# A change to a kernel

A Trainium2 kernel in Tile for eight cores. Each change is traced through the code before it is run; then its result is given, and at the end why.

## The inputs

From the reference program:

~~~python
D_MODEL = 1024
BATCH = 1
SEQ = 256
DEPTH = 2
N_A_LAYERS = DEPTH // 2
N_B_LAYERS = DEPTH - N_A_LAYERS
PLE_DIM = 256
NORM_EPS = 1e-6
GDN_HEADS = 8
GDN_HEAD_DIM = 128
GDN_KEY_DIM = GDN_HEADS * GDN_HEAD_DIM
GDN_VALUE_DIM = GDN_HEADS * GDN_HEAD_DIM
GDN_CONV = 4
GDN_CHUNK = 64
GDN_QKV_DIM = 2 * GDN_KEY_DIM + GDN_VALUE_DIM
GDN_IN_DIM = GDN_QKV_DIM + GDN_VALUE_DIM + 2 * GDN_HEADS
SB_Q_HEADS = 16
SB_KV_HEADS = 4
SB_GROUP = SB_Q_HEADS // SB_KV_HEADS
SB_HEAD_DIM = 64
SB_BLOCK = 128
MOE_GROUPS = 4
MOE_EXPERTS_PER_GROUP = 8
MOE_N_EXPERTS = MOE_GROUPS * MOE_EXPERTS_PER_GROUP
MOE_TOP_K = 2
MOE_D_EXPERT = 256
kernel_name = "yoco_gdn_stickbreak_hmoe"
~~~

The reference program's inputs, by name, type and shape, before any split over the cores:

~~~text
x: bfloat16 [1, 256, 1024]
p: bfloat16 [2, 1, 256, 256]
attn_norm: bfloat16 [2, 1024]
moe_norm: bfloat16 [2, 1024]
ple_norm: bfloat16 [2, 1024]
gdn_w_in: bfloat16 [1, 1024, 4112]
gdn_conv: bfloat16 [1, 4, 3072]
gdn_a_log: bfloat16 [1, 8]
gdn_dt_bias: bfloat16 [1, 8]
gdn_o_norm: bfloat16 [1, 128]
gdn_w_out: bfloat16 [1, 1024, 1024]
kv_norm: bfloat16 [1024]
w_kv: bfloat16 [1024, 512]
sb_w_q: bfloat16 [1, 1024, 1024]
sb_w_out: bfloat16 [1, 1024, 1024]
moe_w_group: bfloat16 [2, 1024, 4]
moe_b_group: bfloat16 [2, 4]
moe_w_expert: bfloat16 [2, 1024, 32]
moe_b_expert: bfloat16 [2, 32]
moe_w_gate: bfloat16 [2, 4, 8, 1024, 256]
moe_w_up: bfloat16 [2, 4, 8, 1024, 256]
moe_w_down: bfloat16 [2, 4, 8, 256, 1024]
ple_w_gate: bfloat16 [2, 1024, 1024]
ple_w_proj: bfloat16 [2, 256, 1024]
final_norm: bfloat16 [1024]
~~~

## The kernel

This version passes the check below. Parts that the changes do not touch are left out, as marked.

~~~python
import math
import concourse.bass as bass
from concourse import mybir
from concourse.masks import make_identity
BF = mybir.dt.bfloat16
HF = mybir.dt.float16
F32 = mybir.dt.float32
I32 = mybir.dt.int32
AF = mybir.ActivationFunctionType
OP = mybir.AluOpType
AX = mybir.AxisListType
ET = mybir.EngineType
ALL = ("core_a", "core_b", "hbm")
GROUPS = [list(range(8))]
EPS = 1e-6
NEG = -30000.0
PAY = 130
SHIFT = 512.0
SLOTS = 32
def input_shard_spec():
    moe = (None, ("core_a", "core_b"), "hbm", None, None)
    col = (None, None, ALL)
# ... lines 23 to 37 left out
def kernel(tc, ins, outs):
    nc = tc.nc
    V, S, G, T, SY = nc.vector, nc.scalar, nc.gpsimd, nc.tensor, nc.sync
# ... lines 41 to 46 left out
    ):
        o_all = [A.tile([128, 8, 128], HF, name=f"o_all{a}") for a in range(2)]
        gd_pool = tc.sbuf_pool(name="gd", bufs=1)
        D = gd_pool.__enter__()
        def bank(dt=F32):
            n = 512 if dt == F32 else 1024
            return PS.tile([128, n], dt, name="bank", tag="bank", bufs=6)
        def acc_bank():
            return PS.tile([128, 512], F32, name="acc", tag="acc", bufs=2)
        x_sb = D.tile([128, 2, 1024], BF, name="x_sb")
# ... lines 57 to 60 left out
        sm1 = D.tile([8, 128], BF, name="sm1")
        S.dma_start(out=sm1[:], in_=ins["attn_norm"][0].rearrange("(k p) -> k p", p=128))
        w_in = D.tile([128, 4, 8, 128], BF, name="w_in")
        w_ab16 = D.tile([128, 8, 16], BF, name="w_ab16")
        S.dma_start(out=w_ab16[:], in_=wiv[:, :, 4096:4112])
        sc2 = D.tile([128, 2], BF, name="sc2")
# ... lines 67 to 70 left out
        def load_in(s):
            SY.dma_start(out=w_in[:, s, :, :], in_=wiv[:, :, bass.ds(pid * 128 + s * 1024, 128)])
        load_in(1)
        smc = D.tile([12, 128], BF, name="smc")
# ... lines 75 to 81 left out
        def rows(ap):
            return ap.rearrange("(p k) n -> p k n", k=8)
        w_gu = [W.tile([128, 4, 8, 2, 256], BF, name=f"w_gu{l}") for l in range(2)]
        w_d = [W.tile([128, 4, 2, 1024], BF, name=f"w_d{l}") for l in range(2)]
        def load_gu_half(l, j, i, h):
            SY.dma_start(
                out=w_gu[l][:, j, 4 * h : 4 * h + 4, i, :],
                in_=rows(ins[("moe_w_gate", "moe_w_up")[i]][l, 0, j])[:, 4 * h : 4 * h + 4, :],
            )
        def load_gu(l, js, parts=(0, 1)):
            for j in js:
                for i in parts:
                    SY.dma_start(
                        out=w_gu[l][:, j, :, i, :],
                        in_=rows(ins[("moe_w_gate", "moe_w_up")[i]][l, 0, j]),
                    )
        load_gu(0, (0,))
        sm2 = A.tile([4, 128], BF, name="sm2")
        SY.dma_start(out=sm2[0:2, :], in_=ins["moe_norm"][:, :])
        SY.dma_start(out=sm2[2:4, :], in_=ins["ple_norm"][:, :])
        onc = D.tile([128, 1], BF, name="onc")
        SY.dma_start(out=onc[:], in_=ins["gdn_o_norm"][0:1, :].rearrange("o p -> p o"))
        load_gu(0, (1,))
        gk = A.tile([128, 2, 8], BF, name="gk")
        SY.dma_start(out=gk[:, 0, :], in_=ins["attn_norm"][1].rearrange("(p k) -> p k", k=8))
        SY.dma_start(out=gk[:, 1, :], in_=ins["kv_norm"].rearrange("(p k) -> p k", k=8))
        wrg = [W.tile([128, 8, 4], BF, name=f"wrg{l}") for l in range(2)]
        wre = [W.tile([128, 8, 32], BF, name=f"wre{l}") for l in range(2)]
        wr = [W.tile([128, 8, 36], BF, name=f"wr{l}") for l in range(2)]
        b_r = A.tile([1, 2, 36], BF, name="b_r")
        fn_b = A.tile([128, 128], BF, name="fn_b")
        def load_router(l):
            SY.dma_start(out=wrg[l][:], in_=rows(ins["moe_w_group"][l]))
            SY.dma_start(out=wre[l][:], in_=rows(ins["moe_w_expert"][l]))
        def merge_router(l):
            V.tensor_copy(out=wr[l][:, :, 0:4], in_=wrg[l][:])
            V.tensor_copy(out=wr[l][:, :, 4:36], in_=wre[l][:])
# ... lines 119 to 122 left out
        w_go = W.tile([128, 8, 128], BF, name="w_go")
        SY.dma_start(out=w_go[:], in_=rows(ins["gdn_w_out"][0]))
        p_sb = A.tile([128, 2, 2, 256], BF, name="p_sb")
        w_pg = [W.tile([128, 8, 128], BF, name=f"w_pg{l}") for l in range(2)]
        w_pp = [W.tile([128, 2, 128], BF, name=f"w_pp{l}") for l in range(2)]
        w_q = W.tile([128, 8, 128], BF, name="w_q")
        w_kv = W.tile([128, 8, 2, 64], BF, name="w_kv")
        w_so = W.tile([128, 8, 128], BF, name="w_so")
        gate_t = A.tile([1, 16], F32, name="gate_t")
        ngate = [0]
        def gate(ap):
            i = ngate[0]
            ngate[0] += 1
            SY.dma_start(out=gate_t[0:1, i : i + 1], in_=ap)
        def load_d(l, fs):
            for f in fs:
                for j in range(4):
                    SY.dma_start(
                        out=w_d[l][:, j, f], in_=ins["moe_w_down"][l, 0, j, f * 128 : f * 128 + 128, :]
                    )
        def load_p(l):
            SY.dma_start(out=p_sb[:, l], in_=ins["p"][l, 0].rearrange("(a p) d -> p a d", p=128))
            SY.dma_start(out=w_pp[l][:], in_=ins["ple_w_proj"][l].rearrange("(k p) n -> p k n", p=128))
        def load_ple(l):
            SY.dma_start(out=w_pg[l][:], in_=rows(ins["ple_w_gate"][l]))
        def load_kv(i):
            kvv = rows(ins["w_kv"])
            pid2 = SY.snap((pid // 2) * 64)
            SY.dma_start(out=w_kv[:, :, i, :], in_=kvv[:, :, bass.ds(pid2 + 256 * i, 64)])
        load_gu(0, (3,))
        load_p(0)
        warm = A.tile([128, 512], HF, name="warm")
        V.memset(warm[:], 0.0)
        idf = A.tile([128, 128], F32, name="idf")
        make_identity(nc, idf[:])
        ones_f = A.tile([128, 128], F32, name="ones_f")
        V.memset(ones_f[:], 1.0)
        ones_h = A.tile([128, 128], HF, name="ones_h")
        V.memset(ones_h[:], 1.0)
        zeros_h = A.tile([128, 128], HF, name="zeros_h")
        V.memset(zeros_h[:], 0.0)
        idb = A.tile([128, 128], BF, name="idb")
        V.tensor_copy(out=idb[:], in_=idf[:])
        idh = A.tile([128, 128], HF, name="idh")
        V.tensor_copy(out=idh[:], in_=idf[:])
        mhalf = A.tile([128, 2], F32, name="mhalf")
        V.memset(mhalf[:], -0.5)
        half = A.tile([128, 2], F32, name="half")
        V.memset(half[:], 0.5)
        onest = A.tile([128, 1], F32, name="onest")
        V.memset(onest[:], 1.0)
        m3_up = A.tile([128, 384], HF, name="m3_up")
        m3_incl = D.tile([128, 384], HF, name="m3_incl")
        m3_out = D.tile([128, 384], HF, name="m3_out")
        m2_in = D.tile([128, 256], HF, name="m2_in")
        m_lo = D.tile([128, 128], HF, name="m_lo")
        for t in (m3_up, m3_incl, m3_out):
            V.memset(t[:, 128:256], 0.0)
        ones_b = A.tile([128, 128], BF, name="ones_b")
        V.memset(ones_b[:], 1.0)
        negones_h = A.tile([128, 128], HF, name="negones_h")
        V.memset(negones_h[:], -1.0)
        pid_v = V.partition_id()
        def select(dst, src, cmp, fill, cm, step, base=0):
            G.affine_select(
                out=dst,
                in_=src,
                pattern=[[step, 128]],
                compare_op=cmp,
                fill=fill,
                base=base,
                channel_multiplier=cm,
            )
        u_incl_f = D.tile([128, 128], F32, name="u_incl_f")
        select(u_incl_f[:], ones_f[:], OP.is_ge, 0.0, -1, 1)
        pre = {}
        for n in "qkv":
            pre[n] = D.tile([128, 259], HF, name="pre_" + n)
            G.memset(pre[n][:, 0:3], 0.0)
        bd_a = D.tile([128, 8, 16], HF, name="bd_a")
        bd_b = D.tile([128, 8, 16], HF, name="bd_b")
# ... lines 204 to 224 left out
        m_lo2 = D.tile([128, 128], HF, name="m_lo2")
        V.tensor_scalar(out=m_lo2[:], in0=m_lo[:], scalar1=NEG, scalar2=None, op0=OP.add)
        def evac(i, out_, in_):
            if i % 2 == 0:
                S.copy(out=out_, in_=in_)
            else:
                V.tensor_copy(out=out_, in_=in_)
        def dummy(n, w=512, dst=None):
            p = bank() if dst is None else dst
            for _ in range(n):
                T.matmul(p[:, 0:w], lhsT=warm[:, 0:128], rhs=warm[:, 0:w], start=True, stop=True)
        def row_bcast(dst_psum, col):
            for a in range(2):
                T.matmul(
                    dst_psum[:, a * 128 : a * 128 + 128],
                    lhsT=col[:, a : a + 1].broadcast_to([128, 128]),
                    rhs=idf[:],
                    is_transpose=True,
                    start=True,
                    stop=True,
                )
        dummy(5)
        ss0 = D.tile([128, 2], F32, name="ss0")
        junk = D.tile([128, 2, 1024], BF, name="junk")
# ... lines 249 to 262 left out
        g0 = D.tile([128, 8], F32, name="g0")
        V.tensor_copy(out=g0[:], in_=ps[:, 0:8])
# ... lines 265 to 270 left out
        ms0 = D.tile([128, 2], F32, name="ms0")
        rstd0 = D.tile([128, 2], F32, name="rstd0")
        xT = D.tile([128, 8, 256], HF, name="xT")
        def x_out(k):
            b_, i_ = where[k]
            src = psx[b_][:, i_ * 256 : i_ * 256 + 256]
            if b_ != 2:
                V.tensor_scalar(out=xT[:, k, :], in0=src, scalar1=g0[:, k : k + 1], scalar2=None, op0=OP.mult)
            else:
                S.activation(out=xT[:, k, :], in_=src, func=AF.Copy, scale=g0[:, k : k + 1])
        for k in (0, 1, 4, 2):
            x_out(k)
        V.tensor_scalar(out=ms0[:], in0=ss0[:], scalar1=1.0 / 1024, scalar2=EPS, op0=OP.mult, op1=OP.add)
# ... lines 284 to 286 left out
        scf = D.tile([128, 2], F32, name="scf")
        V.tensor_copy(out=scf[:], in_=sc2[:])
# ... lines 289 to 306 left out
        rrow0 = D.tile([128, 256], F32, name="rrow0")
        pj = {}
        def proj(s, ks=range(8)):
            if s not in pj:
                pj[s] = bank()
            for k in ks:
                T.matmul(pj[s][:, 0:256], lhsT=w_in[:, s, k, :], rhs=xT[:, k, :], start=k == 0, stop=k == 7)
        def proj_out(s, n):
            V.tensor_tensor(out=pre[n][:, 3:259], in0=pj[s][:, 0:256], in1=rrow0[:], op=OP.mult)
        ps = bank(BF)
        T.transpose(ps[:, 0:12], smc[:], idb[0:12, 0:12])
        gc = D.tile([128, 12], F32, name="gc")
        proj(1)
        nea = D.tile([128, 1], F32, name="nea")
# ... lines 321 to 323 left out
        u = D.tile([128, 2, 2], F32, name="u")
        rc = rstd0[:].unsqueeze(2)
        V.tensor_tensor(out=u[:, 0, :].unsqueeze(2), in0=pabv[:, :, bass.ds(pid_v, 1)], in1=rc, op=OP.mult)
# ... lines 327 to 334 left out
        V.tensor_scalar(out=u[:, 0, :], in0=u[:, 0, :], scalar1=scf[:, 1:2], scalar2=None, op0=OP.add)
        V.tensor_scalar(out=u[:, 1, :], in0=u[:, 1, :], scalar1=80.0, scalar2=None, op0=OP.min)
        V.tensor_copy(out=gc[:], in_=ps[:, 0:12])
        au = D.tile([128, 2], F32, name="au")
        S.activation(out=au[:], in_=u[:, 0, :], func=AF.Abs)
        S.activation(out=au[:], in_=au[:], func=AF.Exp, scale=-1.0)
        lu = D.tile([128, 2], F32, name="lu")
        S.activation(out=lu[:], in_=au[:], func=AF.Ln, bias=onest[:], scale=1.0)
        S.preload_act_table_set("exp_and_others")
        bi = D.tile([128, 2], F32, name="bi")
        S.activation(out=bi[:], in_=u[:, 1, :], func=AF.Exp)
        dg = D.tile([128, 12, 128], HF, name="dg")
        def diag(e, s, js=range(4)):
            for j in js:
                i = 4 * s + j
                e.tensor_scalar(out=dg[:, i, :], in0=idh[:], scalar1=gc[:, i : i + 1], scalar2=None, op0=OP.mult)
        def conv_fm(s, n):
            p = bank()
            for j in range(4):
                T.matmul(
                    p[:, 0:256], lhsT=dg[:, s * 4 + j, :], rhs=pre[n][:, j : j + 256], start=j == 0, stop=j == 3
                )
            return p
        def silu_th(p, name):
            th = D.tile([128, 256], F32, name=name + "_th")
            S.activation(out=th[:], in_=p[:, 0:256], func=AF.Tanh, scale=0.5)
            return th
        def silu_mul(th, p, name, dt):
            y = D.tile([128, 256], dt, name=name)
            V.scalar_tensor_tensor(out=y[:], in0=th[:], scalar=1.0, in1=p[:, 0:256], op0=OP.add, op1=OP.mult)
            return y
# ... lines 366 to 368 left out
        sp = D.tile([128, 2], F32, name="sp")
        V.scalar_tensor_tensor(out=sp[:], in0=u[:, 0, :], scalar=0.0, in1=lu[:], op0=OP.max, op1=OP.add)
        gst = D.tile([128, 2], F32, name="gst")
        V.tensor_scalar(out=gst[:], in0=sp[:], scalar1=nea[:], scalar2=-1.0, op0=OP.mult, op1=OP.mult)
# ... lines 373 to 380 left out
        cols = D.tile([128, 2, 2], F32, name="cols")
# ... lines 382 to 384 left out
        ksq = D.tile([128, 256], BF, name="ksq")
        V.tensor_copy(out=cols[:, 0, :], in_=pg[:, 0:2])
        V.tensor_scalar(out=cols[:, 1, :], in0=pg[:, 0:2], scalar1=-1.0, scalar2=None, op0=OP.mult)
        S.activation(out=ksq[:], in_=k2[:], func=AF.Square)
        V.tensor_scalar(out=bi[:], in0=bi[:], scalar1=-1.0, scalar2=-1.0, op0=OP.mult, op1=OP.add)
        def rowmat(dst, cs, masks):
            if masks is not None:
                T.matmul(dst, lhsT=idh[:], rhs=masks, start=True, stop=False)
            for i, c in enumerate(cs):
                T.matmul(
                    dst[:, i * 128 : i * 128 + 128],
                    lhsT=c.broadcast_to([128, 128]),
                    rhs=idf[:],
                    is_transpose=True,
                    start=False,
                    stop=i == len(cs) - 1,
                )
# ... lines 402 to 407 left out
        e_in = D.tile([128, 2, 128], F32, name="e_in")
# ... lines 409 to 412 left out
        e_out = D.tile([128, 384], F32, name="e_out")
# ... lines 414 to 418 left out
        s2 = D.tile([128, 2], F32, name="s2")
# ... lines 420 to 422 left out
        kn = D.tile([128, 2], F32, name="kn")
        V.tensor_scalar(out=kn[:], in0=psk[:, 0:2], scalar1=4 * EPS, scalar2=None, op0=OP.add)
        V.reciprocal(out=s2[:], in_=s2[:])
        kq = D.tile([128, 2], F32, name="kq")
        G.tensor_tensor(out=kq[:], in0=kn[:], in1=half[:], op=OP.pow)
        B = D.tile([128, 2, 2, 128], HF, name="B")
        T1 = D.tile([128, 2, 128], HF, name="T1")
# ... lines 430 to 442 left out
        u_strict = A.tile([128, 128], HF, name="u_strict")
        u_rank = A.tile([128, 128], HF, name="u_rank")
        select(u_strict[:], ones_h[:], OP.is_gt, 0.0, -1, 1)
        nl_incl = A.tile([128, 128], HF, name="nl_incl")
        select(nl_incl[:], negones_h[:], OP.is_ge, 0.0, 1, -1)
        iota_s = A.tile([128, 8, SLOTS], F32, name="iota_s")
# ... lines 449 to 455 left out
        B2 = D.tile([128, 2, 2, 128], HF, name="B2")
# ... lines 457 to 464 left out
        rs = D.tile([128, 2], F32, name="rs")
        V.scalar_tensor_tensor(out=rs[:], in0=kq[:], scalar=-0.5, in1=s2[:], op0=OP.mult, op1=OP.mult)
        B4 = D.tile([128, 2, 3, 128], HF, name="B4")
# ... lines 468 to 478 left out
        def conv_v(a):
            for j in range(4):
                T.matmul(
                    pv[:, a * 128 : a * 128 + 128],
                    lhsT=pre["v"][:, a * 128 + j : a * 128 + j + 128],
                    rhs=dg[:, 8 + j, :],
                    start=j == 0,
                    stop=j == 3,
                )
        C = D.tile([128, 2, 128], HF, name="C")
        YR = D.tile([128, 3, 128], HF, name="YR")
        eo = [e_out[:, i * 128 : i * 128 + 128] for i in range(3)]
        pgi = [pgk[:, i * 128 : i * 128 + 128] for i in range(3)]
        def l_out(dst, i):
            b = int(i > 0)
            V.scalar_tensor_tensor(
                out=dst, in0=pgi[i], scalar=s2[:, b : b + 1], in1=eo[i], op0=OP.mult, op1=OP.mult
            )
        l_out(C[:, 0], 0)
        l_out(C[:, 1], 2)
        B8 = D.tile([128, 2, 2, 128], HF, name="B8")
        p1 = [bank() for _ in range(2)]
        conv_v(0)
        for b in range(2):
            T.matmul(p1[b][:, 0:128], lhsT=B4[:, b, 1, :], rhs=B4[:, b, 0, :], start=True, stop=True)
            T.matmul(p1[b][:, 128:256], lhsT=idh[:], rhs=B4[:, b, 2, :], start=True, stop=False)
            T.matmul(p1[b][:, 128:256], lhsT=B4[:, b, 0, :], rhs=B4[:, b, 2, :], start=False, stop=True)
            evac(b, B8[:, b].rearrange("p i c -> p (i c)"), p1[b][:, 0:256])
# ... lines 507 to 509 left out
        pvr = D.tile([128, 256], F32, name="pvr")
# ... lines 511 to 519 left out
        ea = D.tile([128, 384], F32, name="ea")
        V.scalar_tensor_tensor(
# ... lines 522 to 524 left out
            in1=pvr[:],
            op0=OP.add,
            op1=OP.mult,
        )
        l_out(YR[:, 2], 1)
        TT = D.tile([128, 2, 128], HF, name="TT")
        p1 = [bank() for _ in range(2)]
        for b in range(2):
            T.matmul(p1[b][:, 0:128], lhsT=idh[:], rhs=B8[:, b, 1, :], start=True, stop=False)
            T.matmul(p1[b][:, 0:128], lhsT=B8[:, b, 0, :], rhs=B8[:, b, 1, :], start=False, stop=True)
            S.copy(out=TT[:, b], in_=p1[b][:, 0:128])
# ... lines 536 to 538 left out
        E1 = D.tile([128, 2, 2, 128], HF, name="E1")
        Y1 = D.tile([128, 384], HF, name="Y1")
        p1 = [bank() for _ in range(2)]
        py = bank()
# ... lines 543 to 552 left out
        def apply(py, e, y):
            for b in range(2):
                T.matmul(py[:, ysl[b]], lhsT=idh[:], rhs=y[:, ysl[b]], start=True, stop=False)
                T.matmul(py[:, ysl[b]], lhsT=e[b], rhs=y[:, ysl[b]], start=False, stop=True)
        pz_ = acc_bank()
        def z_half(a):
            for k in range(8):
                T.matmul(
                    pz_[:, a * 128 : a * 128 + 128],
                    lhsT=xT[:, k, a * 128 : a * 128 + 128],
                    rhs=w_in[:, 3, k, :],
                    start=k == 0,
                    stop=k == 7,
                )
        E2 = D.tile([128, 2, 2, 128], HF, name="E2")
        Y2 = D.tile([128, 384], HF, name="Y2")
# ... lines 569 to 571 left out
        py = bank()
# ... lines 573 to 583 left out
        r0h = D.tile([128, 2], F32, name="r0h")
        V.tensor_scalar(out=r0h[:], in0=rstd0[:], scalar1=0.5, scalar2=None, op0=OP.mult)
        ms4 = D.tile([128, 2], F32, name="ms4")
        V.tensor_scalar(out=ms4[:], in0=ms0[:], scalar1=4.0, scalar2=None, op0=OP.mult)
        q2 = silu_mul(q_th, pq, "q2", HF)
        E4 = D.tile([128, 2, 128], HF, name="E4")
        Y3 = D.tile([128, 384], HF, name="Y3")
        p1 = bank()
        py = bank()
# ... lines 593 to 595 left out
        V.tensor_copy(out=E4[:].rearrange("p b c -> p (b c)"), in_=p1[:, 0:256])
        zth = D.tile([128, 256], F32, name="zth")
# ... lines 598 to 605 left out
        qsq = D.tile([128, 256], BF, name="qsq")
        S.activation(out=qsq[:], in_=q2[:], func=AF.Square, scale=math.sqrt(128 * EPS))
        at = D.tile([128, 384], HF, name="at")
        V.tensor_tensor(out=at[:], in0=pgq[:, 0:384], in1=ea[:], op=OP.mult)
        zg = D.tile([128, 256], F32, name="zg")
        S.preload_act_table_set("natural_log_exp_and_others")
        X = D.tile([128, 384], HF, name="X")
        py = bank()
        apply(py, [E4[:, b] for b in range(2)], Y3)
        V.tensor_copy(out=X[:], in_=py[:, 0:384])
        V.scalar_tensor_tensor(out=zg[:], in0=zth[:], scalar=1.0, in1=pz_[:, 0:256], op0=OP.add, op1=OP.mult)
        pqe = bank()
        for a in range(2):
# ... lines 619 to 621 left out
        qe = D.tile([128, 2], F32, name="qe")
        V.scalar_tensor_tensor(
            out=qe[:], in0=pqe[:, 0:2], scalar=512 * EPS * EPS, in1=ms4[:], op0=OP.add, op1=OP.mult
        )
        pm = bank()
        T.matmul(pm[:, 0:128], lhsT=idh[:], rhs=at[:, 128:256], start=True, stop=False)
        T.matmul(pm[:, 0:128], lhsT=X[:, 256:384], rhs=at[:, 256:384], start=False, stop=True)
        MT = D.tile([128, 128], HF, name="MT")
        V.tensor_copy(out=MT[:], in_=pm[:, 0:128])
# ... lines 631 to 634 left out
        so = D.tile([128, 2], F32, name="so")
        ro = D.tile([128, 2], F32, name="ro")
        on = D.tile([128, 256], HF, name="on")
        o_pay = [A.tile([128, 128], HF, name=f"o_pay{a}") for a in range(2)]
        pot = [bank(HF) for _ in range(2)]
        def out_sq(a):
            S.activation(
                out=junk[:, 0, a * 128 : a * 128 + 128],
                in_=po[a][:, 0:128],
                func=AF.Square,
                scale=math.sqrt(1.0 / 128),
                accum_out=so[:, a : a + 1],
            )
            S.activation(
                out=ro[:, a : a + 1], in_=so[:, a : a + 1], func=AF.Ln, scale=ms4[:, a : a + 1], bias=qe[:, a : a + 1]
            )
            S.activation(out=ro[:, a : a + 1], in_=ro[:, a : a + 1], func=AF.Exp, scale=-0.5)
        onf = D.tile([128, 1], F32, name="onf")
        V.tensor_copy(out=onf[:], in_=onc[:])
        out_sq(0)
        out_sq(1)
        dummy(4)
        for a in range(2):
            sl = slice(a * 128, a * 128 + 128)
            V.scalar_tensor_tensor(
                out=on[:, sl], in0=po[a][:, 0:128], scalar=ro[:, a : a + 1], in1=zg[:, sl], op0=OP.mult, op1=OP.mult
            )
            T.transpose(pot[a][:, 0:128], on[:, sl], idh[:])
            if a == 0:
                S.activation(out=o_pay[a][:], in_=pot[a][:, 0:128], func=AF.Copy, scale=onf[:])
            else:
                V.tensor_scalar(out=o_pay[a][:], in0=pot[a][:, 0:128], scalar1=onf[:], scalar2=None, op0=OP.mult)
        x_c = A.tile([128, 2, 128], BF, name="x_c")
        V.tensor_copy(out=x_c[:], in_=x_sb[:, :, bass.ds(pid_v * 128, 128)])
        gd_pool.__exit__(None, None, None)
        late_pool = tc.sbuf_pool(name="late", bufs=1)
        L = late_pool.__enter__()
        SAME = "R p f -> S p R f"
        ROWS = "R (q i) f -> S (R q) i f"
        def allgather(moves):
            with tc.collective(replica_groups=GROUPS, shared_outs=[m[0][:] for m in moves], sems=len(moves)) as cc:
                incs = [
                    cc.remote_dma_broadcast_einops(
                        d[:], s_[:], remote_sem=sem, repeat=pat, sizes={"i": 8} if pat == ROWS else None
                    )
                    for (d, s_, pat), sem in zip(moves, cc.sems)
                ]
                for (d, _, _), sem, inc in zip(moves, cc.sems, incs):
                    cc.wait_inc(sem, inc, acquire=[d[:]])
        def alltoall(dst, src):
            with tc.collective(replica_groups=GROUPS, shared_outs=[dst], sems=1) as cc:
                (recv,) = cc.sems
                inc = cc.remote_dma_broadcast_einops(dst, src, remote_sem=recv, rearrange="R p S f -> S p R f")
                cc.wait_inc(recv, inc, acquire=[dst])
        def accs_bank():
            return [acc_bank() for _ in range(2)]
        def share_h(accs, gain, name, kfac, loads, during):
            pay = [A.tile([128, 128], HF, name=f"{name}pay{a}", tag=f"sh_pay{a}", bufs=2) for a in range(2)]
            spay = [A.tile([128, 1], F32, name=f"{name}spay{a}", tag=f"sh_spay{a}", bufs=2) for a in range(2)]
            sq = A.tile([128, 256], BF, name=name + "sq", tag="sh_sq", bufs=2)
            p = [bank() for _ in range(2)]
            for a in range(2):
                sl = slice(a * 128, a * 128 + 128)
                h = accs[a][:, 0:128]
                if gain is None:
                    V.tensor_copy(out=pay[a][:], in_=h)
                else:
                    V.tensor_scalar(out=pay[a][:], in0=h, scalar1=gain, scalar2=None, op0=OP.mult)
                S.activation(out=sq[:, sl], in_=h, func=AF.Square)
                T.matmul(p[a][:, 0:1], lhsT=sq[:, sl], rhs=ones_b[:, 0:1], start=True, stop=True)
            for a in range(2):
                V.tensor_scalar(
                    out=spay[a][:],
                    in0=p[a][:, 0:1],
                    scalar1=kfac / 1024,
                    scalar2=kfac * EPS / 8,
                    op0=OP.mult,
                    op1=OP.add,
                )
            hT = [A.tile([128, 8, 128], HF, name=f"{name}hT{a}", tag=f"hT{a}", bufs=2) for a in range(2)]
            sT = [A.tile([128, 8, 1], F32, name=f"{name}sT{a}", tag=f"sT{a}", bufs=2) for a in range(2)]
            allgather([m for a in range(2) for m in ((hT[a], pay[a], ROWS), (sT[a], spay[a], SAME))])
            gate(pay[1][0:1, 0:2].bitcast(F32))
            loads()
            hl = A.tile([128, 2, 256], HF, name=name + "hl", tag="hl", bufs=2)
            for a in range(2):
                sl = slice(a * 128, a * 128 + 128)
                S.copy(out=hl[:, 0, sl], in_=accs[a][:, 0:128])
                V.tensor_tensor(out=hl[:, 1, sl], in0=accs[a][:, 0:128], in1=hl[:, 0, sl], op=OP.subtract)
            during(hl)
            r = []
            for a in range(2):
                ss = A.tile([128, 1], F32, name=f"{name}ss{a}", tag=f"sh_ss{a}", bufs=2)
                V.tensor_reduce(out=ss[:], in_=sT[a][:].rearrange("p r t -> p t r"), axis=AX.X, op=OP.add)
                r.append(A.tile([128, 1], F32, name=f"{name}r{a}", tag=f"sh_r{a}", bufs=2))
                G.tensor_tensor(out=r[a][:], in0=ss[:], in1=mhalf[:, 0:1], op=OP.pow)
            return hT, hl, r
        def residual(accs, hl, which=(0, 1)):
            for a in which:
                for i in range(2):
                    T.matmul(
                        accs[a][:, 0:128],
                        lhsT=idh[:],
                        rhs=hl[:, i, a * 128 : a * 128 + 128],
                        start=i == 0,
                        stop=False,
                    )
        esel = A.tile([32, 32, SLOTS], HF, name="esel")
        gk8 = A.tile([128, 8], BF, name="gk8")
        smT = A.tile([128, 4], F32, name="smT")
        slot = A.tile([128, 1], F32, name="slot")
        b_row = A.tile([128, 2, 36], F32, name="b_row")
        w_q2 = W.tile([128, 8, 128], HF, name="w_q2")
        w_k2 = W.tile([128, 8, 2, 64], HF, name="w_k2")
        w_v2 = W.tile([128, 8, 64], HF, name="w_v2")
        def prep():
# ... lines 751 to 758 left out
            merge_router(0)
            S.copy(out=esel[:], in_=idh[0:32, 0:32].unsqueeze(2).broadcast_to([32, 32, SLOTS]))
            V.scalar_tensor_tensor(
                out=u_rank[:], in0=idh[:], scalar=-SHIFT, in1=u_strict[:], op0=OP.mult, op1=OP.add
            )
            V.tensor_scalar(out=gk8[:], in0=gk[:, 0], scalar1=0.125, scalar2=None, op0=OP.mult)
            slot_i = L.tile([128, 1], I32, name="slot_i")
            G.iota(slot_i[:], [[0, 1]], base=0, channel_multiplier=1)
            V.tensor_scalar(out=slot_i[:], in0=slot_i[:], scalar1=SLOTS - 1, scalar2=None, op0=OP.bitwise_and)
            V.tensor_copy(out=slot[:], in_=slot_i[:])
            V.tensor_scalar(out=slot[:], in0=slot[:], scalar1=-SHIFT, scalar2=None, op0=OP.add)
            dummy(6)
        def fold_q():
            G.tensor_tensor(
                out=w_q2[:], in0=w_q[:], in1=gk8[:].unsqueeze(2).broadcast_to([128, 8, 128]), op=OP.mult
            )
        def fold_k():
            for i in range(2):
                G.tensor_tensor(
                    out=w_k2[:, :, i, :],
                    in0=w_kv[:, :, 0, :],
                    in1=gk[:, 1, :].unsqueeze(2).broadcast_to([128, 8, 64]),
                    op=OP.mult,
                )
        def fold_v():
            V.tensor_tensor(
                out=w_v2[:],
                in0=w_kv[:, :, 1, :],
                in1=gk[:, 1, :].unsqueeze(2).broadcast_to([128, 8, 64]),
                op=OP.mult,
            )
        def embed(l):
            ps = bank(BF)
            for kk in range(2):
                for a in range(2):
                    T.transpose(
                        ps[:, kk * 256 + a * 128 : kk * 256 + a * 128 + 128],
                        p_sb[:, l, a, kk * 128 : kk * 128 + 128],
                        idb[:],
                    )
            pT = L.tile([128, 2, 256], HF, name=f"pT{l}", tag="pT")
            S.copy(out=pT[:].rearrange("p k t -> p (k t)"), in_=ps[:, 0:512])
            return pT
        def embed_out(l, pT):
# ... lines 803 to 812 left out
            e = L.tile([128, 256], HF, name=f"emb{l}", tag="emb")
            S.activation(out=e[:], in_=pe[:, 0:256], func=AF.Copy, scale=0.5)
            return e
        def moe(acc, l):
            nm_ = f"m{l}"
            def tl(shape, dt, n, bufs=1):
                return L.tile(shape, dt, name=nm_ + n, tag="mp_" + n, bufs=bufs)
            def during(hl):
                S.preload_act_table_set("exp_and_others")
                dummy(4)
            def loads():
                if l == 0:
                    load_d(0, (0,))
                    load_kv(0)
                    load_d(0, (1,))
                    load_ple(0)
                    load_kv(1)
                    load_gu(1, (0,), (0,))
                else:
                    load_gu_half(1, 3, 0, 1)
                    load_gu(1, (3,), (1,))
                    load_d(1, (0, 1))
            hT, hl, rstd = share_h(acc, smT[:, l : l + 1], nm_, 1.0, loads, during)
            pr = [bank() for _ in range(2)]
            h_tok = tl([128, 2, 8, 128], HF, "tok")
            lg = tl([128, 2, 36], F32, "lg")
            gm = tl([128, 2], F32, "gm")
            d = tl([128, 2, 4], F32, "d")
            em = tl([128, 2, 4, 8], F32, "em")
            mx = tl([128, 2, 8], F32, "mx")
            for a in range(2):
# ... lines 844 to 846 left out
                for k in range(8):
                    T.transpose(ps[:, k * 128 : k * 128 + 128], hT[a][:, k, 0:128], idh[:])
                S.activation(
                    out=h_tok[:, a].rearrange("p k d -> p (k d)"), in_=ps[:, 0:1024], func=AF.Copy, scale=rstd[a][:]
                )
            def logits(a):
                V.scalar_tensor_tensor(
                    out=lg[:, a, :],
                    in0=pr[a][:, 0:36],
                    scalar=rstd[a][:],
                    in1=b_row[:, l, :],
                    op0=OP.mult,
                    op1=OP.add,
                )
            def group_max(a):
                V.tensor_reduce(out=gm[:, a : a + 1], in_=lg[:, a, 0:4], axis=AX.X, op=OP.max)
            def group_gap(a):
                V.tensor_scalar(
                    out=d[:, a, :], in0=lg[:, a, 0:4], scalar1=gm[:, a : a + 1], scalar2=None, op0=OP.subtract
                )
            def in_group(a):
                V.scalar_tensor_tensor(
                    out=em[:, a],
                    in0=d[:, a].unsqueeze(2).broadcast_to([128, 4, 8]),
                    scalar=1e30,
                    in1=lg[:, a, 4:36].rearrange("p (g e) -> p g e", e=8),
                    op0=OP.mult,
                    op1=OP.add,
                )
            def top(a):
                V.max(out=mx[:, a, :], in_=em[:, a].rearrange("p g e -> p (g e)"))
# ... lines 878 to 888 left out
            ):
                step(a)
            dummy(3)
            emf = em[:].rearrange("p a g e -> p a (g e)")
            sel = tl([128, 2, 32], HF, "sel")
            V.tensor_tensor(out=sel[:], in0=emf, in1=mx[:, :, 1:2].broadcast_to([128, 2, 32]), op=OP.is_ge)
            pp = bank()
            dummy(1)
            T.matmul(pp[:, 0:64], lhsT=u_rank[:], rhs=sel[:].rearrange("p a j -> p (a j)"), start=True, stop=False)
            T.matmul(pp[:, 32:64], lhsT=ones_h[:], rhs=sel[:, 0, :], start=False, stop=True)
# ... lines 899 to 907 left out
            P = tl([128, 8, SLOTS], HF, "P")
            V.tensor_tensor(
                out=P[:].rearrange("p (a j) s -> p a j s", a=2),
                in0=pp[:, 0:64]
                .rearrange("p (a j) -> p a j", a=2)[:, :, mine]
                .unsqueeze(3)
                .broadcast_to([128, 2, 4, SLOTS]),
                in1=iota_s[:].rearrange("p (a j) s -> p a j s", a=2),
                op=OP.is_equal,
            )
            OH = tl([128, 8, 256], HF, "OH")
            def spread(b_, i):
                for r in (2 * i, 2 * i + 1):
                    T.matmul(
                        b_[:, (r % 2) * 256 : (r % 2) * 256 + 256],
                        lhsT=esel[:, 4 * r : 4 * r + 4, :].rearrange("p e s -> p (e s)"),
                        rhs=rank[:],
                        start=True,
                        stop=True,
                    )
            def one_hot(b_, i):
                V.tensor_scalar(
                    out=OH[:, 2 * i : 2 * i + 2, :].rearrange("p r t -> p (r t)"),
                    in0=b_[:, 0:512],
                    scalar1=slot[:],
                    scalar2=None,
                    op0=OP.is_equal,
                )
            pgx = [bank() for _ in range(4)]
            xg = tl([128, 8, 128], HF, "xg")
            if l == 0:
                fold_q()
                fold_k()
            for q in range(4):
                for kk in range(2):
                    k = q * 2 + kk
                    for a in range(2):
                        T.matmul(
                            pgx[q][:, kk * 128 : kk * 128 + 128],
                            lhsT=h_tok[:, a, k, :],
                            rhs=P[:, a * 4 : a * 4 + 4, :].rearrange("p j s -> p (j s)"),
                            start=a == 0,
# ... lines 950 to 976 left out
            gs = tl([128, 2], F32, "gs")
            V.tensor_reduce(out=gs[:], in_=eg[:], axis=AX.X, op=OP.add)
            wf = tl([128, 2], F32, "wf")
            V.scalar_tensor_tensor(out=wf[:], in0=ed[:, :, 4], scalar=1.0, in1=gs[:], op0=OP.add, op1=OP.mult)
            V.reciprocal(out=wf[:], in_=wf[:])
            wl = tl([128, 2, 4], F32, "wl")
# ... lines 983 to 991 left out
            for f in range(2):
                S.activation(out=th[:, f], in_=pgu[f][:, 0:128], func=AF.Tanh, scale=0.5)
                V.scalar_tensor_tensor(
                    out=th[:, f], in0=th[:, f], scalar=1.0, in1=pgu[f][:, 0:128], op0=OP.add, op1=OP.mult
                )
                V.tensor_tensor(out=hh[:, f], in0=pgu[f][:, 128:256], in1=th[:, f], op=OP.mult)
# ... lines 998 to 1013 left out
            for f in range(2):
                T.transpose(pst[f][:, 0:128], hh[:, f], idh[:])
            S.copy(out=ws[:], in_=pws[:, 0:1])
            for f in range(2):
                V.tensor_copy(out=hhT[:, f], in_=pst[f][:, 0:128])
            cnt = tl([1, 1], F32, "cnt")
            V.tensor_reduce(out=cnt[:], in_=pc[0:1, 0:32], axis=AX.X, op=OP.max)
            cnti = tl([1, 1], I32, "cnti")
            V.tensor_copy(out=cnti[:], in_=cnt[:])
            one_hot(ph[0], 0)
            yg = tl([128, 8, 128], HF, "yg")
            py = [bank() for _ in range(4)]
# ... lines 1026 to 1045 left out
            YA = tl([128, 8, 128], HF, "YA")
            e = embed_out(l, pT)
            alltoall(YA[:], yg[:])
            gate(yg[0:1, 7, 126:128].bitcast(F32))
            if l == 0:
# ... lines 1051 to 1054 left out
            for i in range(1, 4):
                one_hot(ph[i], i)
            cv = nc.values_load(cnti[0:1, 0:1], min_val=0, max_val=256)
            with tc.If(cv > SLOTS):
                yp = tl([128, 2, 1024], F32, "yp")
                V.memset(yp[:], 0.0)
                fgu = tl([128, 512], F32, "fgu")
                ft = tl([128, 256], F32, "ft")
                fh = tl([128, 256], HF, "fh")
                fhT = tl([128, 2, 128], HF, "fhT")
                with tc.For_i(0, 4, 1) as j:
                    for a in range(2):
# ... lines 1067 to 1077 left out
                        V.scalar_tensor_tensor(
                            out=ft[:], in0=ft[:], scalar=1.0, in1=fgu[:, 0:256], op0=OP.add, op1=OP.mult
                        )
                        V.tensor_tensor(out=ft[:], in0=ft[:], in1=fgu[:, 256:512], op=OP.mult)
# ... lines 1082 to 1085 left out
                        for f in range(2):
                            T.transpose(pt_[:, f * 128 : f * 128 + 128], fh[:, f * 128 : f * 128 + 128], idh[:])
                        V.tensor_copy(out=fhT[:].rearrange("p f s -> p (f s)"), in_=pt_[:, 0:256])
                        for half in range(2):
                            sl = slice(half * 512, half * 512 + 512)
                            pf = bank()
                            for f in range(2):
                                T.matmul(
                                    pf[:],
                                    lhsT=fhT[:, f],
                                    rhs=w_d[l][:, bass.ds(j, 1), f, sl].rearrange("p o d -> p (o d)"),
                                    start=f == 0,
                                    stop=f == 1,
                                )
                            V.tensor_tensor(out=yp[:, a, sl], in0=yp[:, a, sl], in1=pf[:], op=OP.add)
                yh = tl([128, 8, 2, 128], HF, "yh")
                V.tensor_copy(out=yh[:], in_=yp[:].rearrange("p a (s d) -> p s a d", s=8))
                alltoall(OH[:], yh[:].rearrange("p s a d -> p s (a d)"))
                V.memset(YA[:], 0.0)
                V.tensor_reduce(
                    out=yp[:, 0, 0:256], in_=OH[:].rearrange("p r f -> p f r"), axis=AX.X, op=OP.add
                )
                V.tensor_copy(out=YA[:, 0:2, :].rearrange("p r d -> p (r d)"), in_=yp[:, 0, 0:256])
                V.memset(OH[:], 0.0)
                V.tensor_copy(out=OH[:, 0, 0:128], in_=idh[:])
                V.tensor_copy(out=OH[:, 1, 128:256], in_=idh[:])
            acc2 = accs_bank()
            residual(acc2, hl)
            for a in range(2):
                for r in range(8):
                    T.matmul(
                        acc2[a][:, 0:128],
                        lhsT=YA[:, r, :],
                        rhs=OH[:, r, a * 128 : a * 128 + 128],
                        start=False,
                        stop=r == 7,
                    )
            return acc2, e
        allgather([(o_all[a], o_pay[a], ROWS) for a in range(2)])
        gate(o_pay[1][0:1, 0:2].bitcast(F32))
        SY.dma_start(out=w_q[:], in_=rows(ins["sb_w_q"][0]))
        prep()
        acc = accs_bank()
        for a in range(2):
            T.matmul(acc[a][:, 0:128], lhsT=x_c[:, a, :], rhs=idb[:], start=True, stop=False)
        for a in range(2):
            for k in range(8):
                T.matmul(acc[a][:, 0:128], lhsT=w_go[:, k, :], rhs=o_all[a][:, k, :], start=False, stop=k == 7)
            dummy(1, 128)
        acc, e = moe(acc, 0)
        def ple_gate(acc, l, e, middle):
            nm_ = f"p{l}"
            def loads():
                if l == 0:
                    load_router(1)
                    SY.dma_start(out=w_so[:], in_=rows(ins["sb_w_out"][0]))
                    load_gu_half(1, 0, 1, 0)
            hT, hl, rh = share_h(acc, smT[:, 2 + l : 3 + l], nm_, 4.0, loads, lambda hl: dummy(2))
            th = L.tile([128, 256], HF, name=nm_ + "th", tag="pth")
            m = L.tile([128, 256], HF, name=nm_ + "m", tag="pm")
            pg_ = [bank() for _ in range(2)]
            def z_th(a):
                for k in range(8):
                    T.matmul(
                        pg_[a][:, 0:128], lhsT=hT[a][:, k, 0:128], rhs=w_pg[l][:, k, :], start=k == 0, stop=k == 7
                    )
                sl = slice(a * 128, a * 128 + 128)
                S.activation(out=th[:, sl], in_=pg_[a][:, 0:128], func=AF.Tanh, scale=rh[a][:])
            def half(a):
                sl = slice(a * 128, a * 128 + 128)
                V.tensor_tensor(out=m[:, sl], in0=th[:, sl], in1=e[:, sl], op=OP.mult)
# ... lines 1157 to 1161 left out
        def ple0_middle(hl):
            nxt.append(accs_bank())
            residual(nxt[0], hl)
            for a in range(2):
                T.matmul(nxt[0][a][:, 0:128], lhsT=e[:, a * 128 : a * 128 + 128], rhs=idh[:], start=False, stop=False)
            fold_v()
        m, hl, half = ple_gate(acc, 0, e, ple0_middle)
        acc = nxt[0]
        for a in range(2):
            half(a)
            if a == 1:
                dummy(1)
            T.matmul(acc[a][:, 0:128], lhsT=m[:, a * 128 : a * 128 + 128], rhs=idh[:], start=False, stop=True)
        def at_during(hl):
            S.preload_act_table_set("natural_log_exp_and_others")
            merge_router(1)
            for i in range(2):
                T.matmul(pz[i][:, 0:384], lhsT=idh[:], rhs=m3_up[:], start=True, stop=False)
            dummy(2)
        def at_loads():
            load_gu_half(1, 0, 1, 1)
            load_gu(1, (1, 2))
            load_gu_half(1, 3, 0, 0)
        pz = [bank() for _ in range(2)]
        hT, hl, rstd = share_h(acc, None, "at", 1.0, at_loads, at_during)
        pkq = [bank() for _ in range(2)]
        prr = [bank() for _ in range(2)]
        pv_ = acc_bank()
        rr = L.tile([128, 256], F32, name="rr")
        kq_ = L.tile([128, 2, 256], HF, name="kqT")
        kT, qT = kq_[:, 0], kq_[:, 1]
        vt = L.tile([128, 2, 64], HF, name="vt")
        def row(a):
            T.matmul(
                prr[a][:, 0:128], lhsT=rstd[a][:].broadcast_to([128, 128]), rhs=idf[:], is_transpose=True, start=True, stop=True
            )
        def drain(a):
            sl = slice(a * 128, a * 128 + 128)
            S.copy(out=rr[:, sl], in_=prr[a][:, 0:128])
            V.tensor_tensor(
                out=kq_[:, :, sl],
                in0=pkq[a][:, 0:256].rearrange("p (i c) -> p i c", i=2),
                in1=rr[:, sl].unsqueeze(1).broadcast_to([128, 2, 128]),
                op=OP.mult,
            )
# ... lines 1207 to 1231 left out
        for i in range(2):
            T.matmul(pr_[0][i][:, 0:128], lhsT=idh[:], rhs=m3_up[:, 0:128], start=True, stop=False)
        for i in range(2):
            ph = hp[i]
# ... lines 1236 to 1240 left out
        for i in range(2):
            ph = hp[i]
            d_ = pr_[1][i]
            T.matmul(d_[:, 0:256], lhsT=idh[:], rhs=m3_up[:, 128:384], start=True, stop=False)
            T.matmul(d_[:, 0:128], lhsT=kT[ph, 0:128], rhs=qT[ph, 128:256], start=False, stop=False)
            T.matmul(d_[:, 128:256], lhsT=kT[ph, 128:256], rhs=qT[ph, 128:256], start=False, stop=False)
        po_ = accs_bank()
        dummy(4, dst=po_[1])
        zc = [L.tile([128, 256], F32, name=f"zc{i}") for i in range(3)]
        spz = [L.tile([128, 256], HF, name=f"spz{i}") for i in range(3)]
        atn = [L.tile([128, 256], HF, name=f"atn{i}") for i in range(3)]
        o2_pay = [L.tile([128, 128], HF, name=f"o2_pay{a}") for a in range(2)]
        o2_all = [L.tile([128, 8, 128], HF, name=f"o2_all{a}") for a in range(2)]
# ... lines 1254 to 1257 left out
        def clip(u_):
            for i, src, dst in parts[u_]:
                V.tensor_scalar(out=zc[u_][:, dst], in0=pz[i][:, src], scalar1=60.0, scalar2=None, op0=OP.min)
        def softplus(u_):
            S.activation(out=zc[u_][:], in_=zc[u_][:], func=AF.Exp)
            S.activation(out=zc[u_][:], in_=zc[u_][:], func=AF.Ln, bias=onest[:], scale=1.0)
        def weights(u_):
            for i, src, dst in parts[u_]:
                V.tensor_tensor(out=spz[u_][:, dst], in0=pz[i][:, src], in1=zc[u_][:, dst], op=OP.max)
                p = pr_[int(u_ > 0)][i]
                n = 256 if u_ else 128
                T.matmul(p[:, 0:n], lhsT=nl_incl[:], rhs=spz[u_][:, dst], start=False, stop=u_ == 0)
                if u_:
                    T.matmul(p[:, 0:128], lhsT=negones_h[:], rhs=spz[u_][:, 128:256], start=False, stop=True)
            for i, src, dst in parts[u_]:
                n = 256 if u_ else 128
                S.activation(out=atn[u_][:, dst], in_=pr_[int(u_ > 0)][i][:, 0:n], func=AF.Exp)
# ... lines 1275 to 1286 left out
        V.tensor_copy(out=o2_pay[0][:], in_=po_[0][:, 0:128])
# ... lines 1288 to 1298 left out
        V.tensor_copy(out=o2_pay[1][:], in_=po_[1][:, 0:128])
        allgather([(o2_all[a], o2_pay[a], ROWS) for a in range(2)])
        acc = accs_bank()
        dummy(1)
        for a in range(2):
            residual(acc, hl, (a,))
            if a == 0:
                dummy(1)
            for k in range(8):
                T.matmul(acc[a][:, 0:128], lhsT=w_so[:, k, :], rhs=o2_all[a][:, k, :], start=False, stop=k == 7)
            if a == 0:
                dummy(3)
        acc, e = moe(acc, 1)
        uu = L.tile([128, 256], F32, name="uu")
        pt = []
        def ple1_middle(hl):
            pt.append(bank())
            for a in range(2):
                sl = slice(a * 128, a * 128 + 128)
                for i in range(2):
                    T.matmul(pt[0][:, sl], lhsT=hl[:, i, sl], rhs=idh[:], start=i == 0, stop=i == 1)
            V.tensor_tensor(out=uu[:], in0=pt[0][:, 0:256], in1=e[:], op=OP.add)
        m, hl, half = ple_gate(acc, 1, e, ple1_middle)
        h6 = L.tile([128, 256], F32, name="h6")
        f_payf = [L.tile([128, PAY // 2], F32, name=f"f_pay{a}") for a in range(2)]
        sqf = L.tile([128, 256], BF, name="sqf")
        ssp = L.tile([128, 2], F32, name="ssp")
        sls = [slice(0, 128), slice(128, 256)]
        def f_out(a):
            V.tensor_tensor(out=f_payf[a][:].bitcast(HF)[:, 0:128], in0=h6[:, sls[a]], in1=fn_b[:], op=OP.mult)
        def f_sum(a):
            V.tensor_scalar(
                out=f_payf[a][:, 64:65],
                in0=ssp[:, a : a + 1],
                scalar1=1.0 / 1024,
                scalar2=EPS / 8,
                op0=OP.mult,
                op1=OP.add,
            )
        for a in range(2):
            half(a)
            V.tensor_tensor(out=h6[:, sls[a]], in0=m[:, sls[a]], in1=uu[:, sls[a]], op=OP.add)
            S.activation(out=sqf[:, sls[a]], in_=h6[:, sls[a]], func=AF.Square, accum_out=ssp[:, a : a + 1])
            f_out(a)
            f_sum(a)
        S.preload_act_table_set("natural_log_exp_and_others")
        f_allf = [L.tile([128, 8, PAY // 2], F32, name=f"f_all{a}") for a in range(2)]
        allgather([(f_allf[a], f_payf[a], SAME) for a in range(2)])
        rf = L.tile([128, 2], F32, name="rf")
        fo = [L.tile([128, 8, 128], BF, name=f"fo{a}") for a in range(2)]
        def f_scale(a):
            r_ = rf[:, a : a + 1]
            V.tensor_reduce(out=r_, in_=f_allf[a][:, :, 64:65].rearrange("p r t -> p t r"), axis=AX.X, op=OP.add)
            if a == 0:
                G.tensor_tensor(out=r_, in0=r_, in1=mhalf[:, 0:1], op=OP.pow)
            else:
                S.activation(out=r_, in_=r_, func=AF.Ln)
                S.activation(out=r_, in_=r_, func=AF.Exp, scale=-0.5)
        def f_write(a, lo, hi, on_act):
            src = f_allf[a][:].bitcast(HF)[:, lo:hi, 0:128]
            dst = fo[a][:, lo:hi, :]
            r_ = rf[:, a : a + 1]
            if on_act:
                S.activation(out=dst, in_=src, func=AF.Copy, scale=r_)
            else:
                V.tensor_scalar(out=dst, in0=src, scalar1=r_, scalar2=None, op0=OP.mult)
            (S if on_act else SY).dma_start(
                out=out[0, a * 128 : a * 128 + 128, lo * 128 : hi * 128], in_=dst.rearrange("p r d -> p (r d)")
            )
# ... lines 1368 to 1374 left out
~~~

## The check

Each version is built for the chip and then run in the instruction-level simulator with its race detector on. The run must end, and the outputs must be finite and agree with the reference within bounds. A version can fail by a data race, a semaphore race, a deadlock, NaN or inf, wrong values, a read of memory that it has not written, or a refusal by the build. The simulator fills memory that was never written with NaN and refuses most reads of bytes that still belong to an earlier tile. Tile gives a tile its slot at its first write; tiles of one tag take their slots in the order in which the code first writes them, while other ready work may be reordered; a deadlock over slots is found when the kernel is built.

## Change 1, to the kernel above

~~~diff
--- before.py
+++ after.py
@@ -827,10 +827,9 @@
                     load_d(0, (1,))
                     load_ple(0)
                     load_kv(1)
-                    load_gu(1, (0,), (0,))
+                    load_gu_half(1, 0, 0, 0)
                 else:
-                    load_gu_half(1, 3, 0, 1)
-                    load_gu(1, (3,), (1,))
+                    load_gu(1, (3,))
                     load_d(1, (0, 1))
             hT, hl, rstd = share_h(acc, smT[:, l : l + 1], nm_, 1.0, loads, during)
             pr = [bank() for _ in range(2)]
@@ -915,7 +914,7 @@
                 in1=iota_s[:].rearrange("p (a j) s -> p a j s", a=2),
                 op=OP.is_equal,
             )
-            OH = tl([128, 8, 256], HF, "OH")
+            OH = [tl([128, 2, 256], HF, f"OH{i}") for i in range(4)]
             def spread(b_, i):
                 for r in (2 * i, 2 * i + 1):
                     T.matmul(
@@ -925,9 +924,9 @@
                         start=True,
                         stop=True,
                     )
-            def one_hot(b_, i):
-                V.tensor_scalar(
-                    out=OH[:, 2 * i : 2 * i + 2, :].rearrange("p r t -> p (r t)"),
+            def one_hot(b_, i, eng=V):
+                eng.tensor_scalar(
+                    out=OH[i][:].rearrange("p r t -> p (r t)"),
                     in0=b_[:, 0:512],
                     scalar1=slot[:],
                     scalar2=None,
@@ -1100,23 +1099,24 @@
                             V.tensor_tensor(out=yp[:, a, sl], in0=yp[:, a, sl], in1=pf[:], op=OP.add)
                 yh = tl([128, 8, 2, 128], HF, "yh")
                 V.tensor_copy(out=yh[:], in_=yp[:].rearrange("p a (s d) -> p s a d", s=8))
-                alltoall(OH[:], yh[:].rearrange("p s a d -> p s (a d)"))
+                yr = tl([128, 8, 256], HF, "yr")
+                alltoall(yr[:], yh[:].rearrange("p s a d -> p s (a d)"))
                 V.memset(YA[:], 0.0)
-                V.tensor_reduce(
-                    out=yp[:, 0, 0:256], in_=OH[:].rearrange("p r f -> p f r"), axis=AX.X, op=OP.add
-                )
+                V.tensor_reduce(out=yp[:, 0, 0:256], in_=yr[:].rearrange("p r f -> p f r"), axis=AX.X, op=OP.add)
                 V.tensor_copy(out=YA[:, 0:2, :].rearrange("p r d -> p (r d)"), in_=yp[:, 0, 0:256])
-                V.memset(OH[:], 0.0)
-                V.tensor_copy(out=OH[:, 0, 0:128], in_=idh[:])
-                V.tensor_copy(out=OH[:, 1, 128:256], in_=idh[:])
+                for i in range(4):
+                    V.memset(OH[i][:], 0.0)
+                V.tensor_copy(out=OH[0][:, 0, 0:128], in_=idh[:])
+                V.tensor_copy(out=OH[0][:, 1, 128:256], in_=idh[:])
             acc2 = accs_bank()
             residual(acc2, hl)
+            dummy(2)
             for a in range(2):
                 for r in range(8):
                     T.matmul(
                         acc2[a][:, 0:128],
                         lhsT=YA[:, r, :],
-                        rhs=OH[:, r, a * 128 : a * 128 + 128],
+                        rhs=OH[r // 2][:, r % 2, a * 128 : a * 128 + 128],
                         start=False,
                         stop=r == 7,
                     )
@@ -1139,7 +1139,7 @@
                 if l == 0:
                     load_router(1)
                     SY.dma_start(out=w_so[:], in_=rows(ins["sb_w_out"][0]))
-                    load_gu_half(1, 0, 1, 0)
+                    load_gu_half(1, 0, 0, 1)
             hT, hl, rh = share_h(acc, smT[:, 2 + l : 3 + l], nm_, 4.0, loads, lambda hl: dummy(2))
             th = L.tile([128, 256], HF, name=nm_ + "th", tag="pth")
             m = L.tile([128, 256], HF, name=nm_ + "m", tag="pm")
@@ -1179,9 +1179,8 @@
                 T.matmul(pz[i][:, 0:384], lhsT=idh[:], rhs=m3_up[:], start=True, stop=False)
             dummy(2)
         def at_loads():
-            load_gu_half(1, 0, 1, 1)
+            load_gu(1, (0,), (1,))
             load_gu(1, (1, 2))
-            load_gu_half(1, 3, 0, 0)
         pz = [bank() for _ in range(2)]
         hT, hl, rstd = share_h(acc, None, "at", 1.0, at_loads, at_during)
         pkq = [bank() for _ in range(2)]
~~~

### Trace

1. The diff, hunk by hunk.
 - `loads` in `moe`: layer 0 now loads `w_gu[1]` expert 0, part 0, k-half 0. Layer 1 loads expert 3 whole.
 - `OH` becomes four `[128, 2, 256]` HF tiles under tags `mp_OH0`..`mp_OH3`, one buffer each.
 - `one_hot` writes `OH[i][:]` and gains `eng=V`.
 - Overflow branch: new tile `yr` `[128, 8, 256]` HF, tag `mp_yr`, is the `alltoall` destination. The memsets and identity copies go to `OH[i]`.
 - `dummy(2)` follows `residual(acc2, hl)`, taking one slot of tag `bank`. The last matmuls read `OH[r // 2][:, r % 2, ...]`.
 - `ple_gate` loads: half (1,0,0,1). `at_loads`: expert 0 part 1 whole, and the half of expert 3 is gone.

2. Is every byte of `w_gu[1]` still loaded before layer 1 uses it? `load_gu_half(l, j, i, h)` writes `[:, j, 4h:4h+4, i, :]`.
 - Expert 0: part 0 is k 0..3 from moe 0 and k 4..7 from ple 0. Part 1 is k 0..7 from `load_gu(1, (0,), (1,))`.
 - Experts 1 and 2: `load_gu(1, (1, 2))`, both parts.
 - Expert 3: `load_gu(1, (3,))`, both parts, traced at the `share_h` call of moe 1 and so ahead of the expert matmuls.
 
 Nothing is missing or doubled. Tile orders the readers after these DMAs, so the reshuffle closes.

3. Do the split `OH` indices match? The old write was `OH[:, 2i:2i+2, :]`, flattened to 512 columns.
 - i=0 gives r 0,1 in `OH[0]`; i=3 gives r 6,7 in `OH[3]`.
 - The reader has r=0 -> `OH[0][:, 0]`, r=3 -> `OH[1][:, 1]`, r=7 -> `OH[3][:, 1]`. `spread` places r at column `(r % 2) * 256`, in agreement.
 - Output `"p r t -> p (r t)"` is 512 columns against `b_[:, 0:512]`, fp32 PSUM in and SBUF out on VectorE. It is legal, and `eng` stays V in the printed calls.
 - `one_hot(ph[0], 0)` and the loop `range(1, 4)` write all four tiles before the reads.

4. Does the overflow branch keep its values? Old `OH` held the identity at r=0 columns 0..127 and r=1 columns 128..255, and zero elsewhere. New: four memsets, then `OH[0][:, 0, 0:128]` and `OH[0][:, 1, 128:256]`. The rest multiplies `YA` rows r >= 2, which were memset to zero. `yr` is written by the collective before `tensor_reduce` reads it, since `cc.wait_inc(recv, inc, acquire=[dst])` acquires it. The destination has 8 sources of 256 columns and `yh` is `"p s a d -> p s (a d)"`, also 8 by 256, so shapes agree. The reduction output `yp` is fp32. Values hold.

5. Does `dummy(2)` starve the six `bank` slots or spoil an open group? It writes one fresh `bank` tile, while `acc2` lies in tag `acc`. Two live tiles do not share a bank, so its `start=True` clears no bits of `acc2`; the Trainium skill's PSUM page confines that clear to the output's own bank. The older banks have their readers earlier: `one_hot` for the printed `ph` banks, and the `yg` evacuation feeding `alltoall` for `py` (its lines are left out). `warm` is written once by memset. No printed reader of an older bank comes after this point, so no cycle shows.

6. Space: `yr` adds 8 × 256 × 2 = 4096 bytes per partition under a tag of its own. The `OH` split is neutral, 4 × 1024 against 4096. The old code placed the exchange in `OH`. The weights alone are about 116 KiB, so a byte sum is needed. Small tiles are padded to 32 bytes; D is closed before L opens and is not counted.

7. Pool W: `w_gu` 65536, `w_d` 32768, `w_go` 2048, `wrg` 128, `wre` 1024, `wr` 1152, `w_pg` 4096, `w_pp` 1024, `w_q`/`w_kv`/`w_so` 6144, `w_q2`/`w_k2` 4096, `w_v2` 1024. Sum 119040.
 
 Pool A:
 - `o_all` 4096, `p_sb` 2048 and small loads (`sm2`, `gk`, `b_r`, `fn_b`, `gate_t`) 768: 6912.
 - `warm` 1024, `idf`/`ones_f` 1024, four 16-bit 128-wide tiles 1024, three scalars 96, `m3_up` 768, `ones_b`/`negones_h` 512: 11360.
 - `o_pay` 512, `x_c` 512, three masks 768, `iota_s` 1024: 14176.
 - `share_h` tags at two buffers: `hT` 8192, `hl` 2048, `sq` 1024, `pay` 1024, scalars 512: 26976.
 - `esel` 2048, `b_row` 288, three small 96: 29408.

8. Pool L, printed tiles, before the change.
 - moe tags: `tok` 4096, `lg` 288, `gm`/`d` 64, `em` 256, `mx` 64, `sel` 128, `P` 512, `OH` 4096, `xg` 2048, five small 160, `yg`/`YA` 4096, `yp` 8192, `fgu` 2048, `ft` 1024, `fh`/`fhT` 1024, `yh` 4096: 32192.
 - Others: `slot_i` 32, `pT` 1024, `emb`/`pth`/`pm` 1536, `rr`/`kqT` 2048, `vt` 256, `zc`/`spz`/`atn` 6144, `o2_pay`/`o2_all` 4608, `uu`/`h6` 2048, `f_pay` 576, `sqf`/`ssp` 544, `f_all` 4160, `rf` 32, `fo` 4096: 27104.
 
 L is 59296, and the printed total is 119040 + 29408 + 59296 = 207744.

9. Some declarations are left out, but the printed uses bound their sizes. `th[:, f]` and `hh[:, f]` take 128 columns for two f, `hhT[:, f]` likewise, and `rank[:]` is a 256-column matmul operand. Each needs at least 512 bytes at 16 bits, 2048 together. `ws`, `eg` and `ed` add at least 96. The version before needs at least 209888 bytes.

10. The SBUF page of the Trainium skill gives 224 KiB active per partition on trn2 and about 208 KiB usable after the 16 KiB descriptor scratch: 212992 bytes. Before: 209888, some 3 KiB free. After: 209888 + 4096 = 213984, which is 992 bytes over. Could `yr` share a slot? Its tag `mp_yr` has no other user, and L stays open through the kernel. The left-out pool lines could only raise the count with further buffers. What remains open is whether this build reserves the full 16 KiB; the printed lines do not show it.

11. Weighing: loads, indices, values, banks and collective ordering all close. The single fault is 4096 new bytes where about 3 KiB seem free, met at allocation during the build and so ahead of any run. The margin is under 1 KiB and rests on the stated approximate capacity, so a pass stays possible. The forecast is that the build refuses the kernel for lack of SBUF space.

Verdict before the run: the build refuses it (chance of passing: 40 in 100).

### Result

The version was refused by the build.

~~~text
ValueError: Not enough space for pool "late" with 64.625 kb per partition, max_allocated=0 in MemoryType.SB. There was 62.875 kb per partition left
Pool allocated at kernel.py:671
~~~

## Trying a fix

Steps 6 and 10 found it: `yr` adds 4 kb under `mp_yr`. The message asks 64.625 kb for pool "late" where 62.875 kb was left. A repair needs 1.75 kb; viewing `h_tok`, dead after its printed reads and exactly 4096 bytes, as `yr` removes all 4.

~~~diff
--- before.py
+++ after.py
@@ -1100,8 +1100,8 @@
                 yh = tl([128, 8, 2, 128], HF, "yh")
                 V.tensor_copy(out=yh[:], in_=yp[:].rearrange("p a (s d) -> p s a d", s=8))
-                yr = tl([128, 8, 256], HF, "yr")
-                alltoall(yr[:], yh[:].rearrange("p s a d -> p s (a d)"))
+                yr = h_tok[:].rearrange("p a (q i) d -> p (a q) (i d)", q=4)
+                alltoall(yr, yh[:].rearrange("p s a d -> p s (a d)"))
                 V.memset(YA[:], 0.0)
-                V.tensor_reduce(out=yp[:, 0, 0:256], in_=yr[:].rearrange("p r f -> p f r"), axis=AX.X, op=OP.add)
+                V.tensor_reduce(out=yp[:, 0, 0:256], in_=yr.rearrange("p r f -> p f r"), axis=AX.X, op=OP.add)
                 V.tensor_copy(out=YA[:, 0:2, :].rearrange("p r d -> p (r d)"), in_=yp[:, 0, 0:256])
                 for i in range(4):
~~~

The pool falls to 60.625 kb against 62.875 kb left. The view is contiguous, 8 rows of 256 HF elements, and the exchange again lands in a tile first written before the `If`, as `OH` was. No printed line reads `h_tok` after the exchange; left-out readers likely all come earlier. The remaining risks are the collective's acceptance of a rearranged destination and a later fault, in the added `dummy(2)` or the moved loads, that the allocation error hid. A pass is the likelier result. Chance of passing: 85 in 100.

The patched version passed the check.

The run confirms that the space fault is gone and no second fault shows; the patched version was not run on a chip. The patch cures the fault and keeps the whole change; `yr` only loses a buffer of its own. The forecast's "left-out readers likely all come earlier" is a guess that is not needed: every line of `moe` after the exchange is printed. `yp[:, 1, :]`, free once `yh` is copied, is another place, untried.

## Why change 1 failed

A pool is sized for every tag in it, and a tile used only inside `with tc.If(cv > SLOTS)` is no exception. Its bytes must fit beside the other open pools. The kernel before the change already paid for such tiles (`yp`, `fgu`, `ft`, `fh`, `fhT` and `yh`), but it had none for the receive: `alltoall(OH[:], ...)` received into `OH`, one contiguous tile that the branch could overwrite. Splitting `OH` costs no bytes, but it took away that receive buffer.

On a chip. The build refuses this version, so no program exists and nothing reaches a chip.

The trace in hindsight. The forecast was right, by the right cause: step 6 singled out `yr`, and steps 7 to 10 added the bytes.

Step 4 is false in one sentence: "The rest multiplies `YA` rows r >= 2" leaves out the columns 128 to 255 of r=0 and 0 to 127 of r=1 in `OH[0]`. They multiply `YA` rows 0 and 1, which are not zero, and add nothing only because `OH[0]` was memset to zero. Its conclusion holds.

Step 10 is false in two figures, mainly because its total was a lower bound. "some 3 KiB free" is 62.875 − 60.625 = 2.25 KiB. "992 bytes over" is 1,792. Step 11 carries both on: "about 3 KiB seem free" is again 2.25 KiB, and the margin it calls "under 1 KiB" is 1.75 KiB.

The printed sums recount correctly: 119,040 for W, 29,408 for A, 59,296 for L. Step 9's minimum of 2,144 bytes brings L to 61,440, against 62,080 by the message less `yr`.

Step 9 rested on bounds for left-out declarations, and step 10 on an unprinted reservation. The message settles that doubt: W and A as counted (148,448) plus the 64,384 left make 212,832, within 160 bytes of the 208 KiB taken from the skill page. Steps 2 to 5 found no other fault, and the patched version passed.

To carry over. When a change adds a tile under a tag of its own, for instance because it split a buffer that also served as scratch in a rare branch, add that tile's full bytes to the pool, once for each of its buffers, even if it is used only inside an `If`, and compare with the partition space left by the other open pools.
